# A change to a kernel

A Trainium2 kernel in raw Bass. Each change is traced through the code before it is run; then its result is given, and at the end why.

## The inputs

From the reference program:

~~~python
D_MODEL = 1024
BATCH = 1
SEQ = 1024
DEPTH = 1
DEC_BATCH = 8
DEC_SEQ = 1
PAST_LEN = 8192
PAGE_SIZE = 128
MIX_WIDTH = D_MODEL
SB_WIDTH = MIX_WIDTH // 2
SSM_WIDTH = MIX_WIDTH - SB_WIDTH
SB_HEAD_DIM = 64
SB_HEADS = SB_WIDTH // SB_HEAD_DIM
SB_BIAS_INIT = -8.0
SSM_GROUP = 16
SSM_GROUPS = SSM_WIDTH // SSM_GROUP
SSM_STATE = 64
D_FF = 2816
N_MEM = 256
X_HEADS = 4
X_HEAD_DIM = D_MODEL // X_HEADS
Q_BLOCK = 128
EPS = 1e-6
DT_MIN = 0.001
DT_MAX = 0.1
A_RE_CLIP = -1e-4
kernel_name = 'hymba_stickbreak_s5_macaron_step'
F32 = jnp.float32
~~~

The reference program's inputs, by name, type and shape:

~~~text
x_prompt: float32 [1, 1024, 1024]
x_sample: float32 [8, 1, 1024]
cache_k: float32 [1, 640, 128, 8, 64]
cache_v: float32 [1, 640, 128, 8, 64]
state_ssm_re: float32 [1, 8, 32, 64]
state_ssm_im: float32 [1, 8, 32, 64]
cache_mem_k: float32 [1, 8, 256, 4, 256]
cache_mem_v: float32 [1, 8, 256, 4, 256]
page_table: int32 [8, 64]
mem_prompt: float32 [1, 256, 1024]
g_ffn1: float32 [1, 1024]
w_ffn1_gate: float32 [1, 1024, 2816]
w_ffn1_up: float32 [1, 1024, 2816]
w_ffn1_down: float32 [1, 2816, 1024]
g_mix: float32 [1, 1024]
w_in: float32 [1, 1024, 2048]
sb_bias: float32 [1, 8]
ssm_a_re: float32 [1, 32, 64]
ssm_a_im: float32 [1, 32, 64]
ssm_log_dt: float32 [1, 32]
ssm_b_re: float32 [1, 32, 64, 16]
ssm_b_im: float32 [1, 32, 64, 16]
ssm_c_re: float32 [1, 32, 16, 64]
ssm_c_im: float32 [1, 32, 16, 64]
ssm_d: float32 [1, 512]
w_glu: float32 [1, 512, 512]
b_glu: float32 [1, 512]
g_sb_out: float32 [1, 512]
g_ssm_out: float32 [1, 512]
w_out: float32 [1, 1024, 1024]
g_xattn: float32 [1, 1024]
g_mem: float32 [1, 1024]
w_xq: float32 [1, 1024, 1024]
w_xk: float32 [1, 1024, 1024]
w_xv: float32 [1, 1024, 1024]
w_xo: float32 [1, 1024, 1024]
g_ffn2: float32 [1, 1024]
w_ffn2_gate: float32 [1, 1024, 2816]
w_ffn2_up: float32 [1, 1024, 2816]
w_ffn2_down: float32 [1, 2816, 1024]
g_final: float32 [1024]
~~~

## The kernel

This version passes the check below. Parts that the changes do not touch are left out, as marked.

~~~python
import math
from contextlib import ExitStack
import concourse.bass as bass
from concourse import mybir
from concourse.alu_op_type import AluOpType as ALU
F32 = mybir.dt.float32
F32R = mybir.dt.float32r
I32 = mybir.dt.int32
ACT = mybir.ActivationFunctionType
AX = mybir.AxisListType
ds = bass.ds
P = 128
EPS = 1e-6
KD = 8
NP = 1024
NS = 8
NT = NP + NS
D = 1024
# ... lines 19 to 21 left out
PROMPT_TILES = [(0, 512), (512, 512)]
# ... lines 23 to 26 left out
class Stream:
    def __init__(self, k, name, width=D, more=()):
        self.k, self.width = k, width
        self.slots = [k.raw[:, r] for r in range(RAW_RING)] + list(more)
        self.ring = len(self.slots)
        self.begun = name in k.landed_ahead
        self.landed = list(k.landed_ahead[name]) if self.begun else []
        self.landed += [k.sem(f"{name}_landed{r}") for r in range(len(self.landed), self.ring)]
        self.hi_done = k.sem(f"{name}_hi_done")
        self.lo_done = k.sem(f"{name}_lo_done")
# ... lines 37 to 40 left out
    def load(self, eng, n, c, src, shape=None):
        if self.begun and isinstance(n, int) and n < RAW_RING:
            return
        eng.wait_ge(self.lo_done, n + 1)
        s = self.slot(n, c)
        dst = self.slots[s][:, 0:self.width]
        if shape:
            dst = dst.rearrange("p (k m) -> p k m", k=shape)
        eng.dma_start(dst, src).then_inc(self.landed[s], 16)
# ... lines 50 to 53 left out
    def hi(self, act, n, c, turn, free=None, used=None):
        s = self.slot(n, c)
        act.wait_ge(self.landed[s], 16 * (n // self.ring + 1 if isinstance(n, int) else turn))
        if free is not None:
            act.wait_ge(free, used)
        act.activation(self.k.whi[c % W_RING][:, 0:self.width], self.slots[s][:, 0:self.width], ACT.Copy).then_inc(self.hi_done, 1)
    def lo(self, dve, n, c):
        dve.wait_ge(self.hi_done, n + 1)
        dve.tensor_tensor(self.k.wlo[c % W_RING][:, 0:self.width], self.slots[self.slot(n, c)][:, 0:self.width],
                          self.k.whi[c % W_RING][:, 0:self.width].bitcast(F32), ALU.subtract).then_inc(self.lo_done, 1)
# ... lines 64 to 80 left out
class Late:
    def __init__(self, k, name, tiles, src, gain, hi, lo, square=None, acc=None, root=None, mean=None, banks=(), blocks=KD,
                 first=1):
        self.k, self.tiles, self.src, self.gain, self.blocks, self.first_sums = k, tiles, src, gain, blocks, first
        self.has_root = root is not None
        self.hi_, self.lo_, self.square_, self.acc, self.root, self.mean_, self.banks = hi, lo, square, acc, root, mean, banks
        self.hi_done, self.lo_done, self.squared, self.added, self.summed, self.averaged, self.rooted, self.inverse = (
            k.sem(f"{name}_{s}") for s in ("hi_done", "lo_done", "squared", "added", "summed", "averaged", "rooted", "inverse"))
# ... lines 89 to 91 left out
    def count(self):
        return len(self.tiles) * self.blocks
    def hi(self, act, m):
        t, k, t0, n = self.at(m)
        act.activation(self.hi_[:, k, t0:t0 + n], self.src(k, t0, n), ACT.Copy, scale=self.gain(k)).then_inc(self.hi_done, 1)
    def lo(self, v, m):
        t, k, t0, n = self.at(m)
        v.wait_ge(self.hi_done, m + 1)
        v.scalar_tensor_tensor(out=self.lo_[:, k, t0:t0 + n], in0=self.src(k, t0, n), scalar=self.gain(k),
                               in1=self.hi_[:, k, t0:t0 + n].bitcast(F32), op0=ALU.mult, op1=ALU.subtract).then_inc(self.lo_done, 1)
    def operand(self, pe, t, k):
        pe.wait_ge(self.lo_done, t * self.blocks + k + 1)
    def squares(self, act, t):
        t0, n = self.tiles[t]
# ... lines 106 to 112 left out
    def adds(self, v, t):
# ... lines 114 to 121 left out
    def sums(self, pe, t):
        n = self.tiles[t][1]
        pe.wait_ge(self.added, (t + 1) * (self.blocks - 1))
        if t >= len(self.banks):
            pe.wait_ge(self.averaged, t - len(self.banks) + 1)
        pe.matmul(self.k.ps[self.banks[t % len(self.banks)]][:, 0:n], self.k.ones[:, :], self.acc[:, t, 0:n],
                  start=True, stop=True).then_inc(self.summed, 1)
    def roots(self, act, t):
        t0, n = self.tiles[t]
        act.wait_ge(self.summed, t + 1)
        act.activation(self.mean_[:, t, 0:n], self.k.ps[self.banks[t % len(self.banks)]][:, 0:n], ACT.Copy, scale=1.0 / (self.blocks * P),
                       bias=EPS).then_inc(self.averaged, 1)
        act.wait_ge(self.averaged, t + 1)
        act.activation(self.root[:, t0:t0 + n], self.mean_[:, t, 0:n], ACT.Abs_reciprocal_sqrt).then_inc(self.rooted, 1)
    def invert(self, v, t):
        t0, n = self.tiles[t]
# ... lines 138 to 146 left out
        t0, n = self.tiles[t]
        return self.root[:, t0:t0 + n]
class Final:
# ... lines 150 to 154 left out
    def __init__(self, k, tiles, acc, square):
        self.k, self.tiles, self.acc, self.square = k, tiles, acc, square
        self.flat = acc[:, :, :].rearrange("p t n -> p (t n)")
        self.scaled = k.place("y_T", [P, KD, NT], 0)
        self.rows = k.place("y_rows", [P, 9, D], 32.25)
        self.mean, self.root, self.step = (k.at(f"y_{n}", [P, 9]) for n in ("mean", "root", "step"))
        self.gained, self.squared, self.added, self.summed, self.averaged, self.rooted, self.inverse, self.turned, self.out_act, \
            self.out_dve, self.stored = (k.sem(f"y_{s}") for s in (
# ... lines 163 to 165 left out
    def square_of(self, act, m):
        t, k = divmod(m, KD)
        t0, n = self.tiles[t]
# ... lines 169 to 171 left out
        act.activation(self.square[:, j % 2, 0:n] if k else self.acc[:, t, 0:n], self.k.xT[:, k, t0:t0 + n], ACT.Square).then_inc(self.squared, 1)
    def gain_of(self, act, m):
        t, k = divmod(m, KD)
        t0, n = self.tiles[t]
        act.activation(self.scaled[:, k, t0:t0 + n], self.k.xT[:, k, t0:t0 + n], ACT.Copy,
                       scale=self.k.gains[:, 5, k:k + 1]).then_inc(self.gained, 1)
    def add_of(self, v, m):
# ... lines 179 to 181 left out
        if k:
# ... lines 183 to 185 left out
            v.tensor_tensor(self.acc[:, t, 0:n], self.acc[:, t, 0:n], self.square[:, j % 2, 0:n], ALU.add).then_inc(self.added, 1)
    def sums(self, pe, g):
        b, m, p = self.GROUPS[g]
        pe.wait_ge(self.added, self.TILES_BEFORE[g] * (KD - 1))
        if 0 < g < 3:
            pe.wait_ge(self.averaged, g)
        for j in range(b, b + m):
            i = pe.matmul(self.k.ps[self.SUM_BANK[g]][0:p, j:j + 1], self.flat[:, j * P:j * P + p], self.k.ones[:, 0:1], start=True, stop=True)
        i.then_inc(self.summed, 1)
    def roots(self, act, g):
        b, m, p = self.GROUPS[g]
        act.wait_ge(self.summed, g + 1)
        act.activation(self.mean[0:p, b:b + m], self.k.ps[self.SUM_BANK[g]][0:p, b:b + m], ACT.Copy, scale=1.0 / D, bias=EPS).then_inc(self.averaged, 1)
        act.wait_ge(self.averaged, g + 1)
        act.activation(self.root[0:p, b:b + m], self.mean[0:p, b:b + m], ACT.Abs_reciprocal_sqrt).then_inc(self.rooted, 1)
    def invert(self, v, g):
# ... lines 202 to 210 left out
    def turn(self, pe, b):
        p = self.rows_of(b)
        pe.wait_ge(self.gained, self.TILES_BEFORE[self.GROUP_OF[b]] * KD)
        for half in range(2):
# ... lines 215 to 220 left out
            i.then_inc(self.turned, 1)
    def out_by_act(self, act, b):
        p = self.rows_of(b)
        act.wait_ge(self.turned, 2 * b + 1)
        act.wait_ge(self.inverse, 3 * self.GROUP_OF[b] + 3)
        act.activation(self.rows[0:p, b, 0:512], self.k.ps[2 * b % self.BANKS][0:p, :], ACT.Copy, scale=self.root[0:p, b:b + 1]).then_inc(self.out_act, 1)
    def out_by_dve(self, v, b):
        p = self.rows_of(b)
        v.wait_ge(self.turned, 2 * b + 2)
# ... lines 230 to 240 left out
    def act(self, act):
        self.roots(act, 0)
        self.roots(act, 1)
        for b in range(9):
            self.out_by_act(act, b)
            if b == 3:
                self.roots(act, 2)
                self.roots(act, 3)
    def dve(self, v):
        self.invert(v, 0)
        self.invert(v, 1)
        for b in range(9):
            self.out_by_dve(v, b)
            if b == 3:
                self.invert(v, 2)
                self.invert(v, 3)
    def sp(self, sp):
        o = self.k.o
        for b in range(9):
            sp.wait_ge(self.out_act, b + 1)
            sp.wait_ge(self.out_dve, b + 1)
            dst = o["y_prompt"][b * P:(b + 1) * P, :] if b < 8 else o["y_sample"]
# ... lines 263 to 269 stand in the diff
        self.summed = k.sem(f"{name}_summed")
        self.drained = k.sem(f"{name}_drained")
        assert 6 * len(tiles) % len(banks) == 0 and (count < 12 or count % 6 >= 3)
    def bank(self, c, t):
        return self.banks[(c * len(self.tiles) + t) % len(self.banks)]
# ... lines 275 to 284 left out
    def credits_drain(self, eng):
        eng.sem_inc(self.drained, len(self.banks))
    def act(self, act, drain=None, ahead=True, beside=None):
        T = len(self.tiles)
        def hi(n, c, turn):
            self.w.hi(act, n, c, turn, self.summed, n * T + T)
        def step(n, c, turn):
            self.half = turn - 1
            if drain:
                for t, (t0, size) in enumerate(self.tiles):
                    act.wait_ge(self.summed, n * T + (t + 1 + W_RING * T))
                    drain(n, c, t, t0, size, self.bank(c, t))
            if not isinstance(n, int) or n + 3 < self.count:
                hi(n + 3, (c + 3) % 6, turn + ((c + 3) // 2 - c // 2))
            if beside:
                beside(n)
        if ahead:
            self.act_ahead(act)
        self.units(act, step)
    def weight_at(self, m):
# ... lines 305 to 311 stand in the diff
        for m in range(self.late.count()):
            if (n := self.weight_at(m)) is not None:
                self.w.hi(act, n, n, n // 2 + 1)
            self.late.hi(act, m)
        if self.late.has_root:
            for t in range(len(self.tiles)):
                self.late.squares(act, t)
# ... lines 319 to 325 stand in the diff
        self.w.lo(v, 0, 0)
        later = {self.late.count() - 4: 1, self.late.count() - 1: 2}
        for m in range(self.late.count()):
            self.late.lo(v, m)
            if m in later:
                self.w.lo(v, later[m], later[m])
        if self.late.has_root:
            for t in range(len(self.tiles)):
                self.late.adds(v, t)
    def dve(self, v, drain=None, ahead=True, beside=None):
        T = len(self.tiles)
# ... lines 337 to 343 stand in the diff
            if not isinstance(n, int) or n + 3 < self.count:
                self.w.lo(v, n + 3, (c + 3) % 6)
            if beside:
                beside(n)
        if ahead:
            self.dve_ahead(v)
        self.units(v, step)
    def pe(self, pe, beside=None):
        T = len(self.tiles)
        pe.sem_inc(self.summed, W_RING * T)
        def step(n, c, turn):
            self.w.ready(pe, n)
            for t, (t0, size) in enumerate(self.tiles):
                pe.wait_ge(self.drained, n * T + (t + 1))
# ... lines 358 to 371 stand in the diff
        self.units(pe, step)
class Timetable:
# ... lines 374 to 386 left out
        b, at = divmod(t, self.PERIOD)
# ... lines 388 to 396 left out
        b, at = divmod(t - self.VALUES - (self.PERIOD - 1), self.PERIOD)
# ... lines 398 to 406 left out
class Decode:
# ... lines 408 to 410 left out
    VR = 8
    def __init__(self, k, name):
# ... lines 413 to 438 left out
        self.sums = k.sem(f"{name}_sums")
# ... lines 440 to 446 left out
        self.stored = k.sem(f"{name}_stored")
# ... lines 448 to 463 left out
    def prepare(self, pool):
# ... lines 465 to 469 left out
        for c in range(4):
            rows = self.mask[32 * c:32 * c + 32, :]
# ... lines 472 to 569 left out
    def weigh(self, pe, n):
        b, quad = divmod(n, 16)
# ... lines 572 to 587 left out
class LastKeys:
# ... lines 589 to 594 left out
    def __init__(self, k, q, pages):
        self.k, self.q, self.pages = k, q, pages
        at = lambda name, shape, kb: k.nc.alloc_sbuf_tensor_at(name, shape, F32, offset=k.x_offset + kb * 1024)
        self.kt = at("last_kt", [P, self.KR, self.KC * 512], 0)
        self.z = at("last_z", [P, 512], 16)
        self.keys = k.a["cache_k"].rearrange("g p n -> p g n")
        self.tables_in, self.times_q, self.scored = (k.sem(f"last_{s}") for s in ("tables_in", "times_q", "scored"))
        self.k_in = [k.sem(f"last_k_in{r}") for r in range(self.KR)]
# ... lines 603 to 605 left out
    def load(self, pool, late, prepare):
# ... lines 607 to 632 left out
class LastWeights:
    PAGES = 64
    BANK = 7
    def __init__(self, k, z):
        at = lambda name, shape, kb: k.nc.alloc_sbuf_tensor_at(name, shape, F32, offset=k.x_offset + int(kb * 1024))
        self.k, self.z = k, z
        self.zb, self.e, self.later_sb = (at(f"last_{n}", [P, 512], kb) for n, kb in (("zb", 22), ("e", 24), ("later", 26)))
        self.tri, self.bias = at("last_tri", [P, P], 28), at("last_bias", [P, NS], 28.5)
        self.bias_in, self.consts, self.biased, self.kept, self.softplus_done = (
            k.sem(f"lastw_{s}") for s in ("bias_in", "consts", "biased", "kept", "softplus"))
# ... lines 643 to 669 left out
        self.sums, self.later, self.within, self.logw = (self.k.sem(f"lastw_{s}") for s in ("sums", "later", "within", "logw"))
    def page_sums(self, pe):
        pe.matmul(self.k.ps[self.BANK], self.k.ones[:, :], self.e[:, :], start=True, stop=True).then_inc(self.sums, 1)
    def later_pages(self, v):
        last = 8 * (self.PAGES - 1)
        bank = self.k.ps[self.BANK]
# ... lines 676 to 690 left out
class Values:
    VR = 16
    FIRST = Timetable.WEIGHED_HERE
    COUNT = NS - FIRST
    BANKS = (6, 7)
    def __init__(self, k, vt, w, own, mask, pages):
        self.k, self.vt, self.w, self.own, self.mask, self.pages = k, vt, w, own, mask, pages
        self.values = k.a["cache_v"].rearrange("g p n -> p g n")
        self.v_used, self.own_done, self.columns_done, self.stored, self.exped = (
            k.sem(f"late_v_{s}") for s in ("used", "own_done", "columns", "stored", "exped"))
        self.v_in = [k.sem(f"late_v_in{r}") for r in range(self.VR)]
    def last_weights(self, act):
        act.activation(self.w[:, 1], self.w[:, 1], ACT.Exp).then_inc(self.exped, 1)
    EARLY = 4
    FIRST_PAGES = range(EARLY, EARLY + VR)
    OTHERS = range(EARLY + VR, COUNT * 64)
# ... lines 707 to 710 left out
    def make_mask(pool, mask, made):
        pool.memset(mask[:, :], 1.0).then_inc(made, 1)
        for c in range(4):
            rows = mask[32 * c:32 * c + 32, :]
# ... lines 715 to 720 left out
    def load(self, eng, parity, pages):
        for n in pages[parity::2]:
            m = n - self.EARLY
            if m >= self.VR:
                eng.wait_ge(self.v_used, n // 4 - self.VR // 4 + 1)
            page = eng.value_load(self.pages[0:1, n:n + 1], min_val=0, max_val=639)
            eng.dma_start(self.vt[:, m % self.VR], self.values[:, ds(page, 1), :]).then_inc(self.v_in[m % self.VR], 16)
    def weigh(self, pe, n):
        b, quad = divmod(n, 16)
# ... lines 730 to 758 left out
class Kernel:
    def __init__(self, nc, a, o):
        self.nc, self.a, self.o = nc, a, o
        self.ctx = ExitStack()
        self.cursor = (nc.sbuf_base + 31) // 32 * 32
        self.persistent()
    def sem(self, name):
        return self.nc.alloc_semaphore(name=name)
    def at(self, name, shape, dt=F32):
# ... lines 768 to 782 left out
        self.ident = self.at("ident", [P, P])
        self.ones = self.at("ones", [P, P])
        self.gains = self.at("gains", [P, 7, KD])
        self.b_glu = self.at("b_glu", [P, 4])
        self.osT = self.at("osT", [P, 4, NS])
        self.psum = self.ctx.enter_context(nc.psum_tensor("banks", [P, 8 * 512], F32))
        self.ps = [self.psum[:, b * 512:(b + 1) * 512] for b in range(8)]
        self.arena = self.cursor
        self.ssm_angle, self.ssm_ck, self.ssm_gt, self.ssm_rot, self.ssm_early, self.ssm_states = 13, 60, 66, 210, 18, 46
# ... lines 792 to 802 left out
        self.rows_ahead = self.sem("rows_ahead")
# ... lines 804 to 822 left out
    def samples_ahead(self):
        nc, a, o, ps, place = self.nc, self.a, self.o, self.ps, self.place
# ... lines 825 to 827 left out
        self.hhi = place("a_hhi", [P, KD, NP], 0, F32R)
        self.hlo = place("a_hlo", [P, KD, NP], 32, F32R)
# ... lines 830 to 855 left out
        rows = place("a_rows", [P, 4, P], 62)
# ... lines 857 to 887 left out
        at = {item: n for n, item in enumerate(order)}
# ... lines 889 to 901 left out
        with nc.Block() as block:
# ... lines 903 to 960 left out
            def _(act):
# ... lines 962 to 973 left out
                def take(item, *moves):
                    act.wait_ge(q["turned"], at[item] + 1)
                    for out, in_ in moves:
                        ins = act.activation(out, in_, ACT.Copy)
                    ins.then_inc(q["taken"], 1)
# ... lines 979 to 986 left out
                def squares(tb):
                    act.wait_ge(xp_in[tb % 4], 16 * (tb // 4 + 1))
                    for h in range(2):
                        m = 2 * tb + h
                        if m:
                            act.wait_ge(q["p_squared"], m)
                        act.activation(unused[:, :], xp[:, tb % 4, h * 512:(h + 1) * 512], ACT.Square,
                                       accum_out=ss[:, tb, h:h + 1]).then_inc(q["p_squared"], 1)
# ... lines 995 to 1030 left out
                def hi(m):
                    t, k = divmod(m, KD)
                    act.wait_ge(q["p_scaled"], m + 1)
                    if m == 0:
                        act.wait_ge(q["stored_ck"], 32)
                        act.wait_ge(q["stored_kernels"], 48)
                    act.activation(self.hhi[:, k, t * 512:(t + 1) * 512], scaled[:, m % 2], ACT.Copy).then_inc(q["p_hi"], 1)
# ... lines 1038 to 1254 left out
                def sums(j):
                    pe.wait_ge(q["squared"], j + 1)
                    for k in range(KD):
                        i = mm(SUMS, self.ones[:, :], sq[:, k * NS:(k + 1) * NS], start=k == 0, stop=k == KD - 1)
                    i.then_inc(q["sums"], 1)
# ... lines 1260 to 1370 left out
    def ffn1(self):
        nc, a, ps = self.nc, self.a, self.ps
        self.cursor = self.arena
        name, tiles, gate, up, down = "ffn", PROMPT_TILES, a["w_ffn1_gate"], a["w_ffn1_up"], a["w_ffn1_down"]
        T, N, GROUPS, DOWNS, DR = 2, NP, FF // 256, 2 * KD, 2
        plan = Timetable()
        hhi, hlo = self.hhi, self.hlo
        self.cursor += 2 * 4 * KD * N
        ghi = self.at(f"{name}_ghi", [P, 2, N], F32R)
# ... lines 1380 to 1382 left out
        GATE, UP = (0, 1), (2, 3)
# ... lines 1384 to 1420 left out
                def load(n):
                    if n < len(units):
                        src, parts = weight_unit(n)
                        w.load(sp, n, n % 6, src, parts)
# ... lines 1425 to 1452 left out
                def hi(n):
                    w.hi(act, n, n % 6, n // 2 + 1, *(freed(n) if n >= 3 else (None, None)))
# ... lines 1455 to 1604 left out
                unit_tile("gate", 0, 0, 0)
                unit_tile("gate", 0, 0, 1)
# ... lines 1607 to 1612 left out
                            unit_tile("gate", i + 1, 0, at - 6)
# ... lines 1614 to 1619 left out
    def seven_operands(self, name):
        H, KH = NT // 2, KD // 2
        block = KH * H * 4 / 1024
        where = {"b11": (4, 5), "t2": (6, 7), "t3": (0, 1), "t4": (2, 12), "b21": (3, 8), "t1": (9, 13), "b22": (10, 11)}
        hi = [self.place(f"{name}_{x}_hi", [P, KH, H], block * h, F32R) for x, (h, _) in where.items()]
        lo = [self.place(f"{name}_{x}_lo", [P, KH, H], block * l, F32R) for x, (_, l) in where.items()]
        sums = {x: self.place(f"{name}_{x}", [P, KH, H], block * (16 if x == "t3" else l)) for x, (_, l) in where.items()}
        return hi, lo, [sums[x] for x in where], self.place(f"{name}_acc", [P, 3, 344], 14 * block)
    def seven_ahead(self, proj, gain):
        tiles = ALL_TILES
        H, KH = NT // 2, KD // 2
        B11, T2, T3, T4, _, T1, _ = range(7)
        hi, lo, total, acc = self.seven = self.seven_operands("ffn2")
        b12 = self.place("xo_next_b12", [P, KH, H], 15 * KH * H * 4 / 1024)
        square = self.place("xo_next_square", [P, 3, 344], 14 * KH * H * 4 / 1024 + 4.03125)
# ... lines 1635 to 1638 left out
        def act(eng):
            def beside(n):
# ... lines 1641 to 1654 left out
        def dve(v):
            def beside(n):
# ... lines 1657 to 1685 left out
    def ffn_by_seven(self, name, gate, up, down, gain):
        a, ps = self.a, self.ps
        tiles = ALL_TILES
        T, N = len(tiles), NT
        GROUPS = FF // 256
        TILES_DOWN = KD * T
        H, S, KH = NT // 2, NT // 4, KD // 2
# ... lines 1693 to 1697 left out
        ghi = self.at(f"{name}_ghi", [P, 2, N], F32R)
# ... lines 1699 to 1709 left out
        late = Late(self, f"{name}_n", tiles, None, None, None, None, None, acc, root, mean, [6, 7])
        final = Final(self, tiles, y_acc, y_square)
# ... lines 1712 to 1741 left out
        with self.nc.Block() as block:
# ... lines 1743 to 1756 left out
            def _(act):
# ... lines 1758 to 1796 left out
                def operand(b, src, scale=lambda k: 1.0):
# ... lines 1798 to 1854 left out
            def _(v):
                def low(i, ph, o):
                    n = 7 * ph + o
                    v.wait_ge(w_hi, i * LOS + (n + 1))
                    ins = v.tensor_tensor(half_slot(self.wlo, n), SOURCE[o], half_slot(self.whi, n).bitcast(F32), ALU.subtract)
# ... lines 1860 to 2009 left out
            def _(pe):
# ... lines 2011 to 2030 left out
                def body(i, last):
                    first = is_first(i)
# ... lines 2033 to 2076 left out
    def project_in(self):
# ... lines 2078 to 2081 left out
        hhi = self.at("in_hhi", [P, KD, NP], F32R)
        hlo = self.at("in_hlo", [P, KD, NP], F32R)
        self.cursor = self.after_qkvu - 4 * 4096
        square, acc, mean = (self.at(f"in_{n}", [P, 2, 512]) for n in ("square", "acc", "mean"))
        root = self.place("in_root", [P, NP], 128)
        late = Late(self, "in_n", PROMPT_TILES, lambda k, t0, n: self.xT[:, k, t0:t0 + n],
                    lambda k: self.gains[:, 1, k:k + 1], hhi, hlo, square, acc, root, mean, [6, 7])
# ... lines 2089 to 2092 left out
        with nc.Block() as block:
# ... lines 2094 to 2108 left out
            def _(v):
# ... lines 2110 to 2117 left out
                def beside(n):
# ... lines 2119 to 2127 left out
    def attention(self):
        nc, a, o, ps = self.nc, self.a, self.o, self.ps
        self.cursor = self.after_qkvu
        self.oT = self.at("oT", [P, 4, NT])
# ... lines 2132 to 2141 left out
        self.late_pages = self.place("s_vpages", [1, Values.COUNT * 64], 136.5, I32)
# ... lines 2143 to 2147 left out
        self.late_mask = self.place("s_vmask", [P, 512], 45.5)
# ... lines 2149 to 2155 left out
        S = {n: self.sem(f"at_{n}") for n in names}
# ... lines 2157 to 2176 left out
        with nc.Block() as block:
# ... lines 2178 to 2231 left out
            def _(act):
# ... lines 2233 to 2253 left out
                def take(item):
                    n = number[item]
                    act.wait_ge(S["turned"], n + 1)
                    if item[0] == "rows":
# ... lines 2258 to 2262 left out
                        rows = (ktm, vtm)[which]
# ... lines 2264 to 2307 left out
            def _(pe):
                def scores(s, c):
# ... lines 2310 to 2315 left out
                    for h in range(2):
                        rows = slice(h * 64, h * 64 + 64)
# ... lines 2318 to 2324 left out
                def turn(item):
                    n = number[item]
                    if n >= 2:
# ... lines 2328 to 2330 left out
                        else:
                            pe.wait_ge(S["taken"], sum(x[0] == "turn" for x in items[:n - 1]))
# ... lines 2333 to 2344 left out
                    i.then_inc(S["turned"], 1)
                def values(s):
# ... lines 2347 to 2349 left out
                    if j and qb % 4 == 0:
                        pe.wait_ge(S["out_sb"], 2 * (j - 1) + qb // 4 + 1)
                    if s == 4:
                        pe.wait_ge(last.logw, 1)
                    pe.wait_ge(S["taken"], sum(x[0] == "turn" for x in items[:number[of_step(s)[-1]] + 1]))
# ... lines 2355 to 2377 left out
    def ssm(self):
        nc, a, o, ps = self.nc, self.a, self.o, self.ps
        T, L, C, G = 16, 8, 16, 32
        XW, SW = P + 40, P + 1
        place = self.place
# ... lines 2383 to 2394 left out
        X = self.X
        t = [place(f"s_t{i}", [P, T // 2 * P], at) for i, at in enumerate((99, 103, 48, 56))]
# ... lines 2397 to 2413 stand in the diff
                 "split_lo", "gated", "scaled")
        q = {n: self.sem(f"s_{n}") for n in names}
# ... lines 2416 to 2427 stand in the diff
            def _(sp):
                sp.wait_ge(self.late_pages_in, 16)
                late_v.load(sp, 1, late_v.FIRST_PAGES)
# ... lines 2431 to 2434 left out
                        sp.dma_start(ck[i][:, th], self.ck_dram[i].rearrange("p (t k c) -> p t k c", t=T, k=L + 1)[:, th]).then_inc(q["ck_in"], 16)
                    sp.dma_start(toep[:, gh], self.toep_dram.rearrange("p (g n) -> p g n", g=G)[:, gh]).then_inc(q["toep_in"], 16)
# ... lines 2437 to 2443 stand in the diff
                for j, dst in enumerate(("ssm_re_sample", "ssm_im_sample")):
                    sp.dma_start(o[dst].rearrange("b (t x) -> (b t) x", x=P), srows[:, 2 + j]).then_inc(q["ystores"], 16)
                sp.wait_ge(late_v.v_used, 16 * Values.COUNT - 2)
# ... lines 2447 to 2454 stand in the diff
            def _(pool):
                late_v.prepare(pool)
                late_v.load(pool, 0, late_v.OTHERS)
            @block.scalar
            def _(act):
                glu.credits_drain(act)
                def take(kind, i, out, in_, func=ACT.Copy, last=True, **kw):
                    act.wait_ge(q["quad"], number(kind, i) + 1)
                    ins = act.activation(out, in_, func, **kw)
                    if last:
                        ins.then_inc(q["taken"], 1)
                def bank(kind, i):
                    return ps[number(kind, i) % 4]
# ... lines 2468 to 2480 left out
                take("final", 0, srows[:, 2:4].rearrange("p i x -> p (i x)"), bank("final", 0)[:, 2 * P:4 * P])
                for t_ in range(1, 3):
                    self.first_half.squares(act, t_)
                for i in range(EARLY, 8):
                    take_y(i)
# ... lines 2486 to 2491 stand in the diff
                    if i == 6:
                        act.wait_ge(late_v.v_used, 16 * Values.COUNT)
                        for n in range(2):
                            glu.w.hi(act, n, n, 1)
                    take("turn", i, gT[:, :, i:NP:L], bank("turn", i).rearrange("p (k n) -> p k n", k=4))
                take("turn", 8, gT[:, :, NP:NT], bank("turn", 8)[:, 0:4 * NS].rearrange("p (k n) -> p k n", k=4))
                for b in range(Values.COUNT):
                    late_v.store(act, b)
                act.wait_ge(q["scaled"], 12)
                act.wait_ge(q["taken"], kinds["turn"] + 9)
                act.wait_ge(q["ystores"], 64)
                for t_, (t0, n) in enumerate(ALL_TILES):
# ... lines 2504 to 2516 stand in the diff
                n_v = [0]
                def step(ins):
# ... lines 2519 to 2533 left out
                H = T // 2
# ... lines 2535 to 2537 left out
                for half in range(2):
# ... lines 2539 to 2541 left out
                    v.wait_ge(q["taken"], kinds["gsum"] + (half + 1) * H)
# ... lines 2543 to 2578 left out
                for n in range(2):
                    glu.w.lo(v, n, n)
                for t_, (t0, n) in enumerate(ALL_TILES):
                    v.wait_ge(q["split_hi"], t_ + 1)
                    v.tensor_tensor(glo[:, :, t0:t0 + n], gT[:, :, t0:t0 + n], ghi[:, :, t0:t0 + n].bitcast(F32),
# ... lines 2584 to 2595 stand in the diff
                    n = number(kind, i)
                    if n >= 4:
                        pe.wait_ge(q["taken"], n - 3)
                    return ps[n % 4]
                def done(ins):
                    ins.then_inc(q["quad"], 1)
                mm, turn = pe.matmul, pe.transpose
# ... lines 2603 to 2620 left out
                for kind in ("y", "ysample"):
                    for i in range(8):
                        if kind == "y" and i == EARLY:
# ... lines 2624 to 2626 left out
                            pe.wait_ge(q["v"], self.ssm_states)
# ... lines 2628 to 2647 left out
                                ins = mm(out, s[j], ck[j][r, t_, 1:steps + 1].rearrange("p k c -> p (k c)"), start=False, stop=j == 1)
                        done(ins)
                        if kind == "y" and i == 7:
# ... lines 2651 to 2656 stand in the diff
                    b = quad("turn", l)
                    for m in range(4):
                        ins = turn(b[:, m * P:(m + 1) * P], yg[:, l, m * P:(m + 1) * P], self.ident[:, :])
                    done(ins)
                b = quad("turn", 8)
                for m in range(4):
                    ins = turn(b[:, m * NS:(m + 1) * NS], ys[:, m * P:(m + 1) * P], self.ident[0:NS, 0:NS])
                done(ins)
# ... lines 2665 to 2671 stand in the diff
        for n in shape[1:]:
            size *= n
        assert off + size <= (self.ring_end if ring else self.nc.sbuf_usable_end), name
        return self.nc.alloc_sbuf_tensor_at(name, shape, dt, offset=off)
    def memory(self):
# ... lines 2677 to 2706 stand in the diff
                proj.sp(sp)
                proj.w.next_stage(sp, 16, "mix")
                sp.wait_ge(self.x_back, 16)
                for j, (name, src) in enumerate((("mem_k_prompt", mk), ("mem_v_prompt", self.mv))):
                    sp.wait_ge(out_sb, 4 * j + 4)
# ... lines 2712 to 2723 stand in the diff
                            act.wait_ge(joined, 1)
                        halves[i].squares(act, t)
                    if n in (5, 6, 7, 8):
# ... lines 2727 to 2729 left out
                for i in range(8):
                    act.wait_ge(turned, i + 1)
                    j, b, half = i // 4, i // 2 % 2, i % 2
                    act.activation((mk, self.mv)[j][:, b, half * 512:(half + 1) * 512], ps[4 + i % 4], ACT.Copy).then_inc(out_sb, 1)
            @block.vector
# ... lines 2735 to 2741 stand in the diff
                def beside(n):
                    if n in (2, 3, 4, 5):
                        i, t = NORMS[n - 2]
                        halves[i].adds(v, t)
                    if n in (7, 8, 9, 10):
# ... lines 2747 to 2750 left out
                        for k in range(4):
                            x = half.src(k, t0, size)
                            v.tensor_tensor(x, x, half.inverse_rms(t), ALU.mult).then_inc(mixed, 1)
# ... lines 2754 to 2766 stand in the diff
                        halves[i].sums(pe, t)
                proj.pe(pe, beside)
                pe.wait_ge(proj.drained, 16 + 3)
                pe.wait_ge(halves[1].averaged, 3)
                for i in range(8):
                    j, b, half = i // 4, i // 2 % 2, i % 2
                    if i >= 4:
                        pe.wait_ge(out_sb, i - 3)
# ... lines 2775 to 2777 left out
                    ins.then_inc(turned, 1)
    def add_product(self, name, weight, hi, lo, next_stage, late=None, after=None, ahead=None):
# ... lines 2780 to 2783 left out
        with nc.Block() as block:
# ... lines 2785 to 2794 left out
            def _(v):
                proj.credits_dve(v)
                proj.credits_drain(v)
                def add(n, c, t, t0, size, bank):
                    x = self.xT[:, ds(n, 1), t0:t0 + size]
                    v.tensor_tensor(x, x, self.ps[bank][:, 0:size].rearrange("p (a n) -> p a n", a=1), ALU.add).then_inc(proj.drained, 1)
# ... lines 2801 to 2804 left out
    def mix(self):
        place = self.place
        hi = place("mix_hi", [P, KD, NT], 0, F32R)
        lo = place("mix_lo", [P, KD, NT], 81, F32R)
        late = Late(self, "mix_n", ALL_TILES, lambda k, t0, n: (self.oT, self.ossm)[k // 4][:, k % 4, t0:t0 + n],
                    lambda k: self.gains[:, 6, k:k + 1], hi, lo)
        self.add_product("mix", "w_out", hi, lo, "xq", late, lambda sp: sp.wait_ge(self.memory_stored, 32))
    def cross_queries(self):
        nc, a, place = self.nc, self.a, self.place
# ... lines 2814 to 2819 left out
        square = place("x_square", [P, 2, 344], 37.25)
        late = Late(self, "x_n", ALL_TILES, lambda k, t0, n: self.xT[:, k, t0:t0 + n],
                    lambda k: self.gains[:, 2, k:k + 1], self.xhi, self.xlo, square, acc, root, mean, [6, 7])
        proj = Project(self, "xq", KD, lambda n, c, half: a["w_xq"].rearrange("(k p) n -> p k n", p=P)[:, :, ds(n * P, P)],
                       self.xhi, self.xlo, ALL_TILES, [0, 1, 2, 3, 4, 5], late=late)
        with nc.Block() as block:
# ... lines 2826 to 2832 left out
            def _(v):
                proj.credits_dve(v)
                proj.credits_drain(v)
                def drain(n, c, t, t0, size, bank):
# ... lines 2837 to 2842 left out
    def cross(self):
        nc, a, ps, place = self.nc, self.a, self.ps, self.place
        GR, HEADS, NM, SCALE = 8, 4, 256, 1.0 / 16
# ... lines 2846 to 2850 left out
        sums = place("c_sums", [P, 2, 4], 44.8)
# ... lines 2852 to 2870 left out
        with nc.Block() as block:
            @block.sync
            def _(sp):
                def load(n):
                    if n >= 4:
                        sp.wait_ge(q["reduced"], n - 3)
                    sp.dma_start(cache[:, n % 4], a["cache_mem_k"][n].rearrange("(b p) n -> p b n", p=P)).then_inc(cache_in[n % 4], 16)
                def load_v(b):
                    sp.dma_start(values[b], a["cache_mem_v"][b].rearrange("(b p) n -> p b n", p=P)).then_inc(v_in[b], 16)
                def query(n):
                    if n >= 2:
                        sp.wait_ge(q["product"], n - 1)
                    sp.dma_start(qb[:, n % 2], self.xq_dram[n:n + 1, :].to_broadcast([P, D])).then_inc(qb_in[n % 2], 16)
# ... lines 2884 to 3108 left out
~~~

## The check

Each version is built for the chip and then run in the instruction-level simulator with its race detector on. The run must end, and the outputs must be finite and agree with the reference within bounds. A version can fail by a data race, a semaphore race, a deadlock, NaN or inf, wrong values, a read of memory that it has not written, or a refusal by the build. The simulator fills memory that was never written with NaN and refuses most reads of bytes that still belong to an earlier tile.

## Change 1, to the kernel above

~~~diff
--- before.py
+++ after.py
@@ -263,7 +263,8 @@
             sp.dma_start(dst, self.rows[0:self.rows_of(b), b]).then_inc(self.stored, 16)
         sp.wait_ge(self.stored, 16 * 9)
 class Project:
-    def __init__(self, k, name, count, src, hi, lo, tiles, banks, blocks=KD, late=None, more=(), operand=None):
+    def __init__(self, k, name, count, src, hi, lo, tiles, banks, blocks=KD, late=None, more=(), operand=None, prepared=False):
+        self.prepared = prepared
         self.k, self.count, self.src, self.hi_, self.lo_, self.late, self.operand = k, count, src, hi, lo, late, operand
         self.tiles, self.banks, self.blocks = tiles, banks, blocks
         self.w = Stream(k, name, blocks * P, more)
@@ -305,7 +306,7 @@
         at = (0, 6, 12) if self.late.count() > 15 else (0, 3, 6)
         return at.index(m) if m in at else None
     def act_ahead(self, act):
-        if not self.late:
+        if not self.late or self.prepared:
             for n in range(3):
                 self.w.hi(act, n, n, n // 2 + 1)
             return
@@ -319,7 +320,7 @@
             for t in range(len(self.tiles)):
                 self.late.roots(act, t)
     def dve_ahead(self, v):
-        if not self.late:
+        if not self.late or self.prepared:
             for n in range(3):
                 self.w.lo(v, n, n)
             return
@@ -337,7 +338,7 @@
         def step(n, c, turn):
             if drain:
                 for t, (t0, size) in enumerate(self.tiles):
-                    if self.late and self.late.has_root and n == 0:
+                    if self.late and self.late.has_root and not self.prepared and n == 0:
                         self.late.invert(v, t)
                     v.wait_ge(self.summed, n * T + (t + 1 + W_RING * T))
                     drain(n, c, t, t0, size, self.bank(c, t))
@@ -358,14 +359,14 @@
                 if self.operand and n == 0:
                     self.operand(pe, t)
                 for k in range(self.blocks):
-                    if self.late and n == 0:
+                    if self.late and not self.prepared and n == 0:
                         self.late.operand(pe, t, k)
                     i = three_passes(pe, self.k.ps[self.bank(c, t)][:, 0:size],
                                      self.k.whi[c % 3][:, k * P:(k + 1) * P], self.k.wlo[c % 3][:, k * P:(k + 1) * P],
                                      self.hi_[:, k, t0:t0 + size], self.lo_[:, k, t0:t0 + size], k == 0,
                                      k == self.blocks - 1)
                 i.then_inc(self.summed, 1)
-                if self.late and self.late.has_root and n == self.late.first_sums:
+                if self.late and self.late.has_root and not self.prepared and n == self.late.first_sums:
                     self.late.sums(pe, t)
             if beside:
                 beside(n)
@@ -2397,17 +2398,22 @@
         S = [place("s_S0", [P, T, SW], 24), nc.alloc_sbuf_tensor_at("s_S1", [P, T, SW], F32, offset=self.x_offset + 22 * 1024)]
         yg = place("s_yg", [P, L, 512], 0)
         gT = place("s_gT", [P, 4, NT], 16)
-        ghi = place("s_ghi", [P, 4, NT], 33, F32R)
+        ghi = place("s_ghi", [P, 4, NT], 97.25, F32R)
         glo = place("s_glo", [P, 4, NT], 81, F32R)
         self.ossm = place("ossm", [P, 4, NT], 125.5)
-        sig = place("s_sig", [P, 2, 344], 50)
+        sig = place("s_sig", [P, 2, 344], 113.5)
         self.first_half = Late(self, "mn0", [(0, 344), (344, 344), (688, 336)], lambda k, t0, n: self.oT[:, k, t0:t0 + n], None, None,
                                None, place("s_nsquare", [P, 3, 344], 111.1875), place("s_nacc", [P, 3, 344], 107.125),
                                place("s_nroot", [P, NT], 99), place("s_nmean", [P, 3, 344], 103.0625), [4, 5], blocks=4)
-        self.m_rows = place("m_rows", [P, 2, D], 0)
+        self.m_rows = place("m_rows", [P, 2, D], 32.125)
+        mT = place("m_T", [P, KD, 256], 48.125)
+        self.m_hi, self.m_lo = place("m_hhi", [P, KD, 256], 32.125, F32R), place("m_hlo", [P, KD, 256], 116.5, F32R)
+        self.m_late = m_late = Late(self, "m_n", [(0, 256)], lambda k, t0, n: mT[:, k, t0:t0 + n], lambda k: self.gains[:, 3, k:k + 1],
+                                    self.m_hi, self.m_lo, place("m_square", [P, 2, 256], 40.25), place("m_acc", [P, 1, 256], 61.5),
+                                    place("m_root", [P, 256], 60.5), place("m_mean", [P, 1, 256], 62.5), [6])
         vw = self.late_weights
         late_v = Values(self, place("s_vt", [P, Values.VR, 512], 0, ring=True), vw,
-                        place("s_vown", [P, Values.COUNT, 512], 56), self.late_mask, self.late_pages)
+                        place("s_vown", [P, Values.COUNT, 512], 56.25), self.late_mask, self.late_pages)
         glu = Project(self, "glu", 4, lambda n, c, half: a["w_glu"].rearrange("(k p) n -> p k n", p=P)[:, :, n * P:(n + 1) * P],
                       ghi, glo, ALL_TILES, [0, 1, 2, 3, 4, 5], blocks=4, operand=lambda pe, t: pe.wait_ge(q["split_lo"], t + 1))
         names = ("ck_in", "toep_in", "quad", "taken", "v", "ystores", "split_hi",
@@ -2416,12 +2422,14 @@
         groups_of = lambda i: slice(i // 2 * 8 + i % 2, i // 2 * 8 + 8, 2)
         quads, kinds = 0, {}
         EARLY = 4
-        for kind, n in (("gsum", 16), ("y_early", EARLY), ("final", 1), ("y_late", 8 - EARLY), ("ysample", 8), ("turn", 9)):
+        for kind, n in (("gsum", 16), ("y_early", EARLY), ("final", 1), ("y_late", 8 - EARLY), ("ysample", 4), ("memory", 4), ("ysample_late", 4), ("turn", 9)):
             kinds[kind] = quads
             quads += n
         def number(kind, i):
             if kind == "y":
                 return kinds["y_early"] + i if i < EARLY else kinds["y_late"] + i - EARLY
+            if kind == "ysample" and i >= 4:
+                return kinds["ysample_late"] + i - 4
             return kinds[kind] + i
         with nc.Block() as block:
             @block.sync
@@ -2437,7 +2445,10 @@
                 load_tables(0)
                 late_v.load(sp, 1, late_v.OTHERS[0:24])
                 load_tables(1)
-                late_v.load(sp, 1, late_v.OTHERS[24:])
+                late_v.load(sp, 1, late_v.OTHERS[24:64])
+                sp.wait_ge(q["v"], self.ssm_states)
+                sp.dma_start(self.m_rows[:, :, :], a["mem_prompt"].rearrange("(b p) n -> p b n", p=P)).then_inc(self.rows_ahead, 16)
+                late_v.load(sp, 1, late_v.OTHERS[64:])
                 sp.wait_ge(q["taken"], kinds["final"] + 1)
                 for j, dst in enumerate(("ssm_re_prompt", "ssm_im_prompt")):
                     sp.dma_start(o[dst].rearrange("g p -> (g p)").rearrange("(r x) -> r x", x=P), srows[0:T, j]).then_inc(q["ystores"], 16)
@@ -2447,8 +2458,6 @@
                 glu.sp(sp)
                 sp.wait_ge(q["taken"], kinds["turn"])
                 sp.dma_start(self.xT[:, :, :].rearrange("p k n -> p (k n)"), self.x_dram).then_inc(self.x_back, 16)
-                sp.wait_ge(q["taken"], kinds["turn"] + 9)
-                sp.dma_start(self.m_rows[:, :, :], a["mem_prompt"].rearrange("(b p) n -> p b n", p=P)).then_inc(self.rows_ahead, 16)
                 glu.w.next_stage(sp, 4, "m")
                 sp.wait_ge(q["ystores"], 64)
             @block.gpsimd
@@ -2486,6 +2495,9 @@
                 for t_ in range(3):
                     self.first_half.roots(act, t_)
                 for i in range(8):
+                    if i == 4:
+                        for j in range(4):
+                            take("memory", j, mT[:, 2 * j:2 * j + 2].rearrange("p k n -> p (k n)"), bank("memory", j))
                     take("ysample", i, ys[:, :].rearrange("p (g c) -> p g c", c=C)[:, groups_of(i)],
                          bank("ysample", i)[0:NS].rearrange("p (g n) -> p g n", g=4)[:, :, 0:C], ACT.Gelu_apprx_tanh)
                 for i in range(8):
@@ -2504,13 +2516,20 @@
                     act.activation(ghi[:, :, t0:t0 + n], gT[:, :, t0:t0 + n], ACT.Copy).then_inc(q["split_hi"], 1)
                     if t_ == 0:
                         glu.w.hi(act, 2, 2, 2)
+                for m in range(KD):
+                    m_late.hi(act, m)
+                def beside_sigmoids(n):
+                    if n == 0:
+                        m_late.squares(act, 0)
+                    if n == 2:
+                        m_late.roots(act, 0)
                 def gate(n, c, tt, t0, size, bank_):
                     m = n * 3 + tt
                     if m >= 2:
                         act.wait_ge(q["gated"], m - 1)
                     act.activation(sig[:, m % 2, 0:size], ps[bank_][:, 0:size], ACT.Sigmoid,
                                    bias=self.b_glu[:, n:n + 1]).then_inc(glu.drained, 1)
-                glu.act(act, gate, ahead=False)
+                glu.act(act, gate, ahead=False, beside=beside_sigmoids)
             @block.vector
             def _(v):
                 glu.credits_dve(v)
@@ -2584,12 +2603,21 @@
                                     ALU.subtract).then_inc(q["split_lo"], 1)
                     if t_ == 0:
                         glu.w.lo(v, 2, 2)
+                v.wait_ge(q["ystores"], 64)
+                v.wait_ge(q["taken"], kinds["turn"] + 9)
+                def beside_gate(n):
+                    if n == 0:
+                        for m in range(KD):
+                            m_late.lo(v, m)
+                        m_late.adds(v, 0)
+                    if n == 2:
+                        m_late.invert(v, 0)
                 def gated(n, c, tt_, t0, size, bank_):
                     m = n * 3 + tt_
                     v.wait_ge(glu.drained, 6 + m + 1)
                     v.tensor_tensor(self.ossm[:, n, t0:t0 + size], sig[:, m % 2, 0:size], gT[:, n, t0:t0 + size],
                                     ALU.mult).then_inc(q["gated"], 1)
-                glu.dve(v, gated, ahead=False)
+                glu.dve(v, gated, ahead=False, beside=beside_gate)
             @block.tensor
             def _(pe):
                 def quad(kind, i):
@@ -2651,6 +2679,13 @@
                             for t_ in range(3):
                                 self.first_half.sums(pe, t_)
                         weigh(2 if kind == "y" and i < EARLY else 1)
+                        if kind == "ysample" and i == 3:
+                            pe.wait_ge(self.rows_ahead, 16)
+                            for j in range(4):
+                                b = quad("memory", j)
+                                for m in range(4):
+                                    ins = turn(b[:, m * P:(m + 1) * P], self.m_rows[:, m % 2, (2 * j + m // 2) * P:(2 * j + m // 2 + 1) * P], self.ident[:, :])
+                                done(ins)
                 pe.wait_ge(q["taken"], kinds["turn"])
                 for l in range(8):
                     weigh(1)
@@ -2665,7 +2700,11 @@
                 for b in range(Values.COUNT):
                     late_v.columns(pe, b)
                 pe.wait_ge(q["taken"], kinds["turn"] + 9)
-                glu.pe(pe)
+                def sums_of_memory(n):
+                    if n == 2:
+                        pe.wait_ge(late_v.stored, Values.COUNT)
+                        m_late.sums(pe, 0)
+                glu.pe(pe, sums_of_memory)
     def place(self, name, shape, kb, dt=F32, ring=False):
         off = (self.ring_start if ring else self.arena) + int(kb * 1024) // 32 * 32
         size = 4
@@ -2677,30 +2716,23 @@
         nc, a, o, ps = self.nc, self.a, self.o, self.ps
         NM = 256
         place = self.place
-        rows = self.m_rows
-        mT = place("m_T", [P, KD, NM], 8)
-        hhi = place("m_hhi", [P, KD, NM], 16, F32R)
-        hlo = place("m_hlo", [P, KD, NM], 24, F32R)
+        hhi, hlo, late = self.m_hi, self.m_lo, self.m_late
         self.mkT = place("mkT", [P, KD, NM], 48)
-        mvT = place("m_vT", [P, KD, NM], 32)
-        mk = place("m_k", [P, 2, D], 40)
+        mvT = place("m_vT", [P, KD, NM], 16)
+        mk = place("m_k", [P, 2, D], 32.25)
         self.mv = place("mv", [P, 2, D], 56)
-        late = Late(self, "m_n", [(0, NM)], lambda k, t0, n: mT[:, k, t0:t0 + n], lambda k: self.gains[:, 3, k:k + 1], hhi, hlo,
-                    place("m_square", [P, 2, NM], 81), place("m_acc", [P, 1, NM], 83), place("m_root", [P, NM], 84),
-                    place("m_mean", [P, 1, NM], 85), [4], first=0)
-        square = place("mn_square", [P, 8, 344], 109)
+        square = place("mn_square", [P, 8, 344], 0)
         halves = [Late(self, "mns", [(NP, NS)], lambda k, t0, n: self.oT[:, k, t0:t0 + n], None, None, None,
-                       place("mns_square", [P, 4, NS], 120), place("mns_acc", [P, 1, NS], 120.25), place("mns_root", [P, NT], 92),
-                       place("mns_mean", [P, 1, NS], 120.5), [3], blocks=4),
+                       place("mns_square", [P, 4, NS], 15), place("mns_acc", [P, 1, NS], 15.25), place("mns_root", [P, NT], 92),
+                       place("mns_mean", [P, 1, NS], 15.5), [3], blocks=4),
                   Late(self, "mn1", ALL_TILES, lambda k, t0, n: self.ossm[:, k, t0:t0 + n], None, None, None, square,
                        place("mn_acc", [P, 3, 344], 100.25), place("mn_root", [P, NT], 96.125),
                        place("mn_mean", [P, 3, 344], 104.5), [5, 6, 7], blocks=4)]
         NORMS = [(1, 0), (1, 1), (1, 2), (0, 0)]
         view = lambda n: a[n].rearrange("(k p) n -> p k n", p=P)
         proj = Project(self, "m", 16, lambda n, c, half: view(("w_xk", "w_xv")[c % 2])[:, :, ds(half * P, P)],
-                       hhi, hlo, [(0, NM)], [0, 1, 2], late=late, more=[place(f"m_raw{i}", [P, D], 64 + 0 * i)[:, :] for i in range(0)] + [place(f"m_raw{i}", [P, D], at)[:, :] for i, at in enumerate((121, 86.5))])
-        mT_ps, mT_sb, turned, out_sb, joined, mixed = (
-            self.sem(f"m_{n}") for n in ("T_ps", "T_sb", "turned", "out_sb", "joined", "mixed"))
+                       hhi, hlo, [(0, NM)], [0, 1, 2], late=late, prepared=True, more=[place(f"m_raw{i}", [P, D], 64 + 0 * i)[:, :] for i in range(0)] + [place(f"m_raw{i}", [P, D], at)[:, :] for i, at in enumerate((11, 86.5))])
+        turned, out_sb, joined, mixed = (self.sem(f"m_{n}") for n in ("turned", "out_sb", "joined", "mixed"))
         with nc.Block() as block:
             @block.sync
             def _(sp):
@@ -2712,12 +2744,9 @@
                     sp.dma_start(o[name].rearrange("(b p) n -> p b n", p=P), src[:, :, :]).then_inc(self.memory_stored, 16)
             @block.scalar
             def _(act):
-                act.activation(self.oT[:, :, NP:NT], self.osT[:, :, :], ACT.Copy).then_inc(joined, 1)
-                for i in range(4):
-                    act.wait_ge(mT_ps, i + 1)
-                    act.activation(mT[:, 2 * i:2 * i + 2].rearrange("p k n -> p (k n)"), ps[4 + i], ACT.Copy).then_inc(mT_sb, 1)
-                act.wait_ge(mT_sb, 4)
                 def beside(n):
+                    if n == 0:
+                        act.activation(self.oT[:, :, NP:NT], self.osT[:, :, :], ACT.Copy).then_inc(joined, 1)
                     if n in (1, 2, 3, 4):
                         i, t = NORMS[n - 1]
                         if i == 0:
@@ -2735,7 +2764,6 @@
             def _(v):
                 proj.credits_dve(v)
                 proj.credits_drain(v)
-                v.wait_ge(mT_sb, 4)
                 def drain(n, c, t, t0, size, bank):
                     dst = (self.mkT, mvT)[n % 2]
                     v.tensor_tensor(dst[:, n // 2, :], ps[bank][:, 0:size], late.inverse_rms(0), ALU.mult).then_inc(proj.drained, 1)
@@ -2754,13 +2782,6 @@
                 proj.dve(v, drain, beside=beside)
             @block.tensor
             def _(pe):
-                pe.wait_ge(self.rows_ahead, 16)
-                for i in range(4):
-                    for m in range(4):
-                        k, b = 2 * i + m // 2, m % 2
-                        j = pe.transpose(ps[4 + i][:, m * P:(m + 1) * P], rows[:, b, k * P:(k + 1) * P], self.ident[:, :])
-                    j.then_inc(mT_ps, 1)
-                pe.wait_ge(mT_sb, 4)
                 def beside(n):
                     if n in (5, 6, 7, 8):
                         i, t = NORMS[n - 5]
~~~

### Trace

1. The hunks in order.
- `Project` gains `prepared`. It skips the norm work in `act_ahead`, `dve_ahead`, `dve`'s `invert`, and `pe`'s `late.operand` and `late.sums`.
- `ssm` layout (KiB above the arena): `ghi` 33 to 97.25, `sig` 50 to 113.5, `m_rows` 0 to 32.125, `s_vown` 56 to 56.25. `mT`, `m_hi`, `m_lo` and `m_late` (bank 6) now live here.
- Quad kinds: `ysample` splits 4+4 around a new `memory` of 4.
- SP loads `m_rows` between `OTHERS[24:64]` and `OTHERS[64:]`.
- ACT, DVE and PE gain the memory transposes, split, squares, sums and inverse.
- `memory()` loses its transposes and moves its buffers. `joined` moves into `beside(0)`.

2. Extents. `gT` is 4·1032·4 = 16512 B, so 16–32.125. `m_rows` and `m_hi` occupy 32.125–40.125, `m_square` 40.25–42.25, `mT` 48.125–56.125. `glo` occupies 81–97.125, `ghi` 97.25–113.375, `sig` 113.5–116.19, `m_lo` 116.5–124.5, and `ossm` starts at 125.5. The mask at 45.5–47.5 is untouched.
The pairs used together are disjoint.

3. Does `ghi` hit the first half's norm? `s_nroot` (99), `s_nmean` (103.06), `s_nacc` (107.125) and `s_nsquare` (111.19–115.22) all lie under `ghi` or `sig`. Before the first `ghi` write ACT does `act.wait_ge(q["scaled"], 12)`; three tiles by four blocks is 12, the last use of that root. `s_t0` and `s_t1` at 99 and 103 belong to the earlier state computation. That wait closes it.

4. Quad numbering. PE runs ysample 0–3, memory 0–3, ysample 4–7. ACT at `i == 4` takes memory 0–3 before ysample 4. `number` sends ysample 4 to `ysample_late`, directly after memory. Both engines count the same sequence, with banks `n % 4` and the wait `taken >= n - 3`. Each memory quad fills 4·128 = 512 columns, one bank. Destination column m holds block `2*j + m//2` and row block `m % 2`, which matches the flattened `mT[:, 2j:2j+2]`. Later waits use `kinds["turn"]`, which moves with the list.

5. Can PE's `wait_ge(self.rows_ahead, 16)` deadlock against SP? SP first loads `OTHERS[24:64]`, whose last odd page is 83, needing `v_used >= 83//4 - 4 + 1 = 17`. The printed weighs before the memory quads are 2·4 + 4 + 4 = 16, one short. The turns add 8 and ysample 4–7 adds 4, for 28 printed. `OTHERS[64:]`, with 20 pages ahead of `OTHERS`, together with the buffer spacing (56.25 to 60.5) fits COUNT = 2, hence 32 quads.

6. Resolving that shortfall. ACT waits for all `16*COUNT` = 32 before turn 6, and nothing printed after the turn loop weighs. At least four more must therefore sit in omitted lines; those are either before the y loop or in its omitted part around `i == EARLY`. All of these precede ysample 3, so `v_used` is at least 20 there, and 17 is met. Pages for the first 20 quads end at 79, and SP has issued through 83, with Pool supplying the other parity; any later page comes from `OTHERS[64:]`, which SP goes on to issue without waiting for the `m_rows` load. The wait on `q["v"]` has the same value that PE needs before late y, so it holds nothing PE still owes. No cycle.

7. Who else uses 32.125–40.125 when the `m_rows` DMA lands? SP waits for all 46 state steps on DVE first. Declarations in 2383–2394 are left out, as is where `X` lies, so a PE reader there cannot be excluded or shown. `S0` ends at 24 + 8.0625 = 32.0625, below it. The printed lines show no conflict.

8. `mT` overlaps `s_t2` (48–52). ACT writes it after a memory quad, which PE issues after `pe.wait_ge(q["v"], self.ssm_states)`. `s_vown` now reaches 60.25 and may touch the tables if `ssm_ck = 60` is an offset. The second batch's half starts at 58.25 and needs all 32 weighs, after the ysample reads of `ck`. That order closes it.

9. Split. `m_late.hi` reads `mT` written on ACT itself, but `act.wait_ge(q["taken"], kinds["turn"] + 9)` stands between and covers the memory takes. It overwrites `m_rows` only after those quads, hence after PE's reads. DVE's `lo` waits `hi_done`. DVE also waits `ystores` 64 (four stores of 16) and the turns before writing `m_lo`. SP issues those stores before `glu.sp`, so that wait ends.

10. Interlock inside glu. ACT step 0: three gates, `hi(3)`, then squares. DVE step 0: three gated products, `lo(3)`, then `lo` ×8 and adds. With two square slots ACT may wait for `added`; DVE reaches adds because `hi(3)` precedes squares on ACT. PE step 2 needs drained up to 9: six credits plus step 0's three gates. PE then waits `added >= 7` from DVE's beside 0, sums, ACT roots at n = 2, DVE inverts at n = 2. ACT step 3 needs `gated` up to 10; DVE passes its invert once roots finish. No loop.

11. Bank 6. The glu uses banks 0–5. PE waits `late_v.stored >= COUNT` before writing bank 6, formerly a value bank. The body of `store` is left out; ACT issues it per batch, and a one-per-batch increment fits `COUNT`. The Trainium skill's page on PSUM makes two engines in one bank and quadrant a collision, and this wait separates them.

12. `memory()` lifetimes. `mkT` (48–56) covers the dead `mT`. `mvT` is 16–24. `mn_square` is 0–10.75, the first extra raw slot 11–15, the mns square, acc and mean 15–15.53, all over the dead `yg`. `mk` (32.25–40.25) covers the live `m_hi`, and `mv` (56–64) covers the live `m_root` (60.5–61.5). ACT writes both only after `turned`, and PE turns only after `proj.drained` reaches 19, i.e. all 16 drains. By then matmuls and inverse reads are done.

13. `mk` during the next stage: `mix_hi` is 0–32.25 and ends where `mk` begins, so its output DMA is not overwritten. Mix's SP also waits `memory_stored` 32.

14. Removed waits. `mT_ps` and `mT_sb` go with all their users. Without `late.operand`, PE reads `m_hi` and `m_lo` written in the previous block. `ossm` crosses the same block boundary from DVE to ACT's squares in the passing flow, so the boundary likely orders engines. `joined` at n = 0 precedes ACT's own wait at n = 4. Bias-free copies and the fp32 transposes stay legal.

15. Weighing. The riskiest new access is the early `m_rows` load, closed as far as printed by `sp.wait_ge(q["v"], self.ssm_states)`. Next is bank 6, closed by the `stored` wait. Next is `mv` over `m_root`, closed by `proj.drained`. The residual doubt is the unprinted placement near 32–40 KiB, where a conflict would be a race. No printed line leads to a failure; the forecast is a pass.

Verdict before the run: it passes the check (chance of passing: 73 in 100).

### Result

The version passed the check. It also gave the right result on a Trainium2 chip.

## Why change 1 passed

A near version failed with a data race:

~~~text
RaceCondition: Single-core race (core 0)
READ(m_hlo_25714) without proper synchronization with prior op WRITE(mkT_28968) which is DVE instruction #1545, but this READ is only synchronized with DVE instructions through #1543.
Prior Instruction I-29131 : DVE TensorTensor wait:S[m_summed]>=4 out=[dt.float32@mkT_28968_set:[[2048, 128], [1, 256]]] in=[dt.float32@banks_set:[[4096, 128], [1, 256]], dt.float32@m_root_25717_set:[[256, 128], [1, 256]]] op=AluOpType.mult  update:S[m_drained]++1
[cut]
~~~

From that version to this one:

~~~diff
--- before.py
+++ after.py
@@ -2408,8 +2408,8 @@
         self.m_rows = place("m_rows", [P, 2, D], 32.125)
         mT = place("m_T", [P, KD, 256], 48.125)
-        self.m_hi, self.m_lo = place("m_hhi", [P, KD, 256], 32.125, F32R), place("m_hlo", [P, KD, 256], 40.125, F32R)
+        self.m_hi, self.m_lo = place("m_hhi", [P, KD, 256], 32.125, F32R), place("m_hlo", [P, KD, 256], 116.5, F32R)
         self.m_late = m_late = Late(self, "m_n", [(0, 256)], lambda k, t0, n: mT[:, k, t0:t0 + n], lambda k: self.gains[:, 3, k:k + 1],
-                                    self.m_hi, self.m_lo, place("m_square", [P, 2, 256], 116.5), place("m_acc", [P, 1, 256], 118.5),
-                                    place("m_root", [P, 256], 60.5), place("m_mean", [P, 1, 256], 119.5), [6])
+                                    self.m_hi, self.m_lo, place("m_square", [P, 2, 256], 40.25), place("m_acc", [P, 1, 256], 61.5),
+                                    place("m_root", [P, 256], 60.5), place("m_mean", [P, 1, 256], 62.5), [6])
         vw = self.late_weights
         late_v = Values(self, place("s_vt", [P, Values.VR, 512], 0, ring=True), vw,
@@ -2720,10 +2720,10 @@
         self.mkT = place("mkT", [P, KD, NM], 48)
         mvT = place("m_vT", [P, KD, NM], 16)
-        mk = place("m_k", [P, 2, D], 24)
+        mk = place("m_k", [P, 2, D], 32.25)
         self.mv = place("mv", [P, 2, D], 56)
-        square = place("mn_square", [P, 8, 344], 109)
+        square = place("mn_square", [P, 8, 344], 0)
         halves = [Late(self, "mns", [(NP, NS)], lambda k, t0, n: self.oT[:, k, t0:t0 + n], None, None, None,
-                       place("mns_square", [P, 4, NS], 120), place("mns_acc", [P, 1, NS], 120.25), place("mns_root", [P, NT], 92),
-                       place("mns_mean", [P, 1, NS], 120.5), [3], blocks=4),
+                       place("mns_square", [P, 4, NS], 15), place("mns_acc", [P, 1, NS], 15.25), place("mns_root", [P, NT], 92),
+                       place("mns_mean", [P, 1, NS], 15.5), [3], blocks=4),
                   Late(self, "mn1", ALL_TILES, lambda k, t0, n: self.ossm[:, k, t0:t0 + n], None, None, None, square,
                        place("mn_acc", [P, 3, 344], 100.25), place("mn_root", [P, NT], 96.125),
@@ -2732,5 +2732,5 @@
         view = lambda n: a[n].rearrange("(k p) n -> p k n", p=P)
         proj = Project(self, "m", 16, lambda n, c, half: view(("w_xk", "w_xv")[c % 2])[:, :, ds(half * P, P)],
-                       hhi, hlo, [(0, NM)], [0, 1, 2], late=late, prepared=True, more=[place(f"m_raw{i}", [P, D], 64 + 0 * i)[:, :] for i in range(0)] + [place(f"m_raw{i}", [P, D], at)[:, :] for i, at in enumerate((121, 86.5))])
+                       hhi, hlo, [(0, NM)], [0, 1, 2], late=late, prepared=True, more=[place(f"m_raw{i}", [P, D], 64 + 0 * i)[:, :] for i in range(0)] + [place(f"m_raw{i}", [P, D], at)[:, :] for i, at in enumerate((11, 86.5))])
         turned, out_sb, joined, mixed = (self.sem(f"m_{n}") for n in ("turned", "out_sb", "joined", "mixed"))
         with nc.Block() as block:
~~~

The easiest break is `m_lo`, which now outlives its own block. It is written by DVE in `ssm` and read by PE as `self.lo_[:, k, t0:t0 + size]` through all 16 units of `memory()`. Meanwhile DVE drains into `mkT` from the first unit.

In the near version `m_hlo` began at 40.125. It is 8·256·4 = 8192 B, so it ended at 48.125, while `mkT` begins at 48. The last 128 bytes of block k = 7 are the first 128 bytes of `mkT[:, 0, :]`. The message names this pair: the DVE write waits `S[m_summed]>=4`, that is three credits plus unit 0, so it is the first drain. A PE read of `m_hlo` is ordered only through DVE #1543, not #1545. Even when ordered, later units would read overwritten operand bytes.

`place("m_hlo", [P, KD, 256], 116.5, F32R)` puts it at 116.5–124.5. That range held `m_square`, `m_acc` and `m_mean`, and in `memory()` `mn_square` (109–119.75), the `mns` buffers and the raw slot at 121. Those moved away, to 40.25, 61.5, 62.5, 0, 15 and 11. The deciding rule, from the message and the code's offsets, is that bytes still to be read may not be rewritten without order.

The trace in hindsight. Steps 2 and 12 carried the forecast: the extents, and which buffers die before `memory()` writes over them. The counts hold on recomputing: page 83 needs `v_used` 17, the printed weighs before the memory quads are 16, `drained` 19 is 16 + 3, and `mix_hi` ends at 32.25.

The gap is that `m_lo` was never compared with `mkT` or the other `memory()` buffers, which is where the near version broke. Step 6 guessed where the left-out weighs stand; steps 7, 8 and 11 leaned on left-out declarations or bodies. The pass settles the doubts about deadlock and about 32–40 KiB for this run in the simulator; the right result on the chip is a separate run.

To carry over. When a preparation moves into an earlier block, list the start and end offsets of each operand it leaves behind and compare them with every buffer the consuming block writes before the operand's last read. An overlap of 128 bytes is enough.
